# A change to a kernel

A Trainium2 kernel in raw Bass. Each change is traced through the code before it is run; then its result is given, and at the end why.

## The inputs

From the reference program:

~~~python
D_MODEL = 1024
BATCH = 1
SEQ = 256
DEPTH = 1
DEC_BATCH = 8
DEC_SEQ = 1
PAST_LEN = 2048
PAGE_SIZE = 128
SSM_D_INNER = 2 * D_MODEL
SSM_HEADDIM = 64
SSM_HEADS = SSM_D_INNER // SSM_HEADDIM
SSM_GROUPS = 4
SSM_STATE = 128
SSM_CONV = 4
SSM_CHUNK = 128
SSM_CONV_CH = SSM_D_INNER + 2 * SSM_GROUPS * SSM_STATE
ATT_HEADS = 16
ATT_KV_HEADS = 4
ATT_GROUP = ATT_HEADS // ATT_KV_HEADS
ATT_HEAD_DIM = D_MODEL // ATT_HEADS
ATT_Q_DIM = ATT_HEADS * ATT_HEAD_DIM
ATT_KV_DIM = ATT_KV_HEADS * ATT_HEAD_DIM
WINDOW = 128
ROPE_THETA = 10000.0
MEM_LEN = 256
MEM_HEADS = 4
MEM_HEAD_DIM = D_MODEL // MEM_HEADS
MEM_Q_DIM = MEM_HEADS * MEM_HEAD_DIM
MOE_GROUPS = 4
MOE_EXPERTS_PER_GROUP = 8
MOE_EXPERTS = MOE_GROUPS * MOE_EXPERTS_PER_GROUP
MOE_TOP_K = 2
MOE_D_FF = 256
N_BRANCHES = 3
EPS = 1e-6
OFF_Z = N_BRANCHES * D_MODEL
OFF_XBC = OFF_Z + SSM_D_INNER
OFF_DT = OFF_XBC + SSM_CONV_CH
OFF_Q = OFF_DT + SSM_HEADS
OFF_K = OFF_Q + ATT_Q_DIM
OFF_V = OFF_K + ATT_KV_DIM
~~~

The reference program's inputs, by name, type and shape:

~~~text
x_prompt: float32 [1, 256, 1024]
x_sample: float32 [8, 1, 1024]
state_conv: float32 [1, 8, 3, 3072]
state_ssm: float32 [1, 8, 32, 64, 128]
cache_swa_k: float32 [1, 8, 128, 4, 64]
cache_swa_v: float32 [1, 8, 128, 4, 64]
cache_mem_k: float32 [1, 8, 256, 4, 256]
cache_mem_v: float32 [1, 8, 256, 4, 256]
mem_prompt: float32 [1, 256, 1024]
norm1_g: float32 [1, 1024]
w_in: float32 [1, 1024, 10784]
ssm_conv_w: float32 [1, 4, 3072]
ssm_conv_b: float32 [1, 3072]
ssm_dt_bias: float32 [1, 32]
ssm_a_log: float32 [1, 32]
ssm_d: float32 [1, 32]
ssm_norm_g: float32 [1, 2048]
att_q_norm_g: float32 [1, 64]
att_k_norm_g: float32 [1, 64]
att_sink: float32 [1, 16]
mem_norm_g: float32 [1, 1024]
w_mem_kv: float32 [1, 1024, 2048]
mem_q_norm_g: float32 [1, 256]
mem_k_norm_g: float32 [1, 256]
w_br_ssm: float32 [1, 2048, 1024]
w_br_swa: float32 [1, 1024, 1024]
w_br_mem: float32 [1, 1024, 1024]
w_out: float32 [1, 1024, 1024]
norm2_g: float32 [1, 1024]
w_router_group: float32 [1, 1024, 4]
b_router_group: float32 [1, 4]
w_router_expert: float32 [1, 1024, 32]
b_router_expert: float32 [1, 32]
w_exp_gate: float32 [1, 32, 1024, 256]
w_exp_up: float32 [1, 32, 1024, 256]
w_exp_down: float32 [1, 32, 256, 1024]
~~~

## The kernel

This version passes the check below. Parts that the changes do not touch are left out, as marked.

~~~python
from contextlib import ExitStack
import numpy as np
import concourse.bass as bass
from concourse import mybir
P = 128
D_MODEL = 1024
SEQ = 256
BATCH_S = 8
PAST_LEN = 2048
T = SEQ + BATCH_S
KT = D_MODEL // P
D_INNER = 2048
HEADDIM = 64
SSM_HEADS = 32
# ... lines 15 to 23 left out
MEM = 256
# ... lines 25 to 35 left out
OFF_Q = OFF_DT + SSM_HEADS
# ... lines 37 to 40 left out
CW = 256
CHUNK = KT * CW
WBUFS = 3
SLOTS = 32
QUAD = P // SLOTS
QUADS = EXPERTS // QUAD
ALL_ROUNDS = -(-T // SLOTS)
PIECE = KT * D_FF
ALU = mybir.AluOpType
# ... lines 50 to 55 stand in the diff
                  ("ssm_d", XS_T), ("gq", 1), ("gk", 1), ("gmq", 2), ("gmk", 2), ("g2", KT), ("sink_col", 1),
                  ("dt_bias", SSM_HEADS), ("a_log", SSM_HEADS), ("route_b", ROUTES), ("sink", 16)):
    VEC[_name] = (_at, _n)
    _at += _n
# ... lines 60 to 68 left out
MAP = {}
def _place(*names):
    at = 0
    for name, words in names:
        MAP[name] = (at, words)
        at += words
    assert at <= 55200, at
_place(
    ("HN", KT * T),
    ("W", WBUFS * CHUNK),
    ("X", CONV_T * T),
    ("C", CONV_T * T),
    ("Q", 8 * T),
    ("KD", KV * T),
    ("MQ", 8 * T),
    ("VT", 3 * KV * HD),
    ("XD", 2 * D_INNER),
# ... lines 86 to 91 stand in the diff
    ("tab", TAB_W), ("vec", VEC_W),
# ... lines 93 to 104 stand in the diff
        drained = [ctx.enter_context(nc.semaphore(f"drained{i}")) for i in range(8)]
        sems, counts = {}, {}
        def sem(name):
            if name not in sems:
                sems[name] = ctx.enter_context(nc.semaphore(name))
                counts[name] = 0
            return sems[name]
        def at(name, a=0, b=None, rows=P):
            off, n = MAP[name]
            b = n if b is None else b
            return M[0:rows, off + a:off + b]
        def tiles(name, w, a=0, b=None, rows=P):
            return at(name, a, b, rows).rearrange("p (j w) -> p j w", w=w)
        def tab(name, rows=P):
            a, n = TAB[name]
            return at("tab", a, a + n, rows)
        def vec(name, a=0, b=None, rows=P):
            off, n = VEC[name]
            b = n if b is None else b
            return at("vec", off + a, off + b, rows)
# ... lines 125 to 128 left out
        def done(eng, instruction, name):
            s = sem(name)
            counts[name] += 1
            instruction.then_inc(s, 1)
            eng.wait_ge(s, counts[name])
        HN, X, C, Z = tiles("HN", T), tiles("X", T), tiles("C", T), tiles("Z", T)
        Q, KD, MQ, G = tiles("Q", T), tiles("KD", T), tiles("MQ", T), tiles("G", T)
        MK, MV, VT = tiles("MK", MEM), tiles("MV", D_MODEL), tiles("VT", KV * HD)
        XD = tiles("XD", D_INNER)
        DT, DTA, AC, WE = (tiles(n, SSM_HEADS) for n in ("DT", "DTA", "AC", "WE"))
        BT = tiles("BT", 4 * STATE)
        RS, TQ = at("RS"), at("TQ")
        EX = at("EX").rearrange("p (a j b) -> p a j b", a=2, b=BATCH_S)
# ... lines 142 to 156 stand in the diff
        BB = at("S", 2048, 3072)
        SM, PTs = at("XD", 0, 1024), at("XD", 1024, 2048)
        RING = [at("C", 4224, 6272), at("XD", 2048, 4096)]
        EIGHTS = at("SQ", 0, 512).rearrange("p (t b c) -> p t b c", b=BATCH_S, c=BATCH_S)
        FOURS = at("SQ", 512, 1536).rearrange("p (g b c) -> p g b c", g=KV, b=BATCH_S)
        ZEROS = at("SQ", 1536, 1536 + MEM)
        SSM = at("X", 5120, 5504)
        X1 = HN
        mk_at = MAP["MK"][0]
        MERGED = M[:, mk_at:mk_at + 8 * T].rearrange("p (j w) -> p j w", w=T)
        X1SQ = M[:, mk_at + 8 * T:mk_at + 12 * T].rearrange("p (j w) -> p j w", w=T)
        X1G = M[:, mk_at + 12 * T:mk_at + 16 * T].rearrange("p (j w) -> p j w", w=T)
        X1GS = tiles("S", BATCH_S, 160, 224)
        SSQ, RTOK = at("S", 224, 227), at("S", 227, 230)
        WR = at("S", 256, 256 + KT * ROUTES).rearrange("p (k n) -> p k n", n=ROUTES)
        COMB = at("S", 600, 600 + 96).rearrange("p (t e) -> p t e", e=EXPERTS)
        MASK, PLACE = (at("S", a, a + 96).rearrange("p (t e) -> p t e", e=EXPERTS) for a in (700, 800))
        ONE, ONEW = (at("S", a, a + 3 * P).rearrange("p (t j s) -> p t j s", t=3, s=SLOTS) for a in (1600, 2000))
        BACK = at("S", 2400, 2400 + T)
        HTOK = tiles("W", D_MODEL, 0, 3 * D_MODEL)
        HG = tiles("W", P, 3072, 4096)
        DOWNED = at("W", 4096, 5120)
        SG, ACTV = at("W", 5120, 5376), at("W", 5376, 5632)
        ACTT = tiles("W", P, 5632, 5888)
# ... lines 181 to 192 left out
        chunks = []
        def cols(w, c0, n=CW, k0=0):
            return w[k0:k0 + D_MODEL, c0:c0 + n].rearrange("(k p) n -> p k n", p=P)
        for i in range(8):
            chunks.append((("mem", i), [(cols(w_mem, CW * i), 0, CW)]))
        for i in range(12):
            chunks.append((("xbc", i), [(cols(w_in, OFF_XBC + CW * i), 0, CW)]))
        chunks.append((("dt", 0), [(cols(w_in, OFF_DT, SSM_HEADS), 0, SSM_HEADS)]))
        for i in range(2):
            chunks.append((("kd", i), [(cols(w_in, OFF_K + HD * (2 * i + g), HD), P * g + HD * twice, HD)
                                       for g in range(2) for twice in range(2)]))
        chunks.append((("v", 0), [(cols(w_in, OFF_V), 0, CW)]))
        for i in range(4):
            chunks.append((("q", i), [(cols(w_in, OFF_Q + CW * i), 0, CW)]))
        for i in range(4):
            chunks.append((("mq", i), [(cols(w_in, OFF_MQ + CW * i), 0, CW)]))
        for i in range(8):
            chunks.append((("z", i), [(cols(w_in, OFF_Z + CW * i), 0, CW)]))
        for i in range(12):
            chunks.append((("gate", i), [(cols(w_in, OFF_GATE + CW * i), 0, CW)]))
        for i in range(4):
            chunks.append((("swa", i), [(cols(ins["w_br_swa"], CW * i), 0, CW)]))
            chunks.append((("memb", i), [(cols(ins["w_br_mem"], CW * i), 0, CW)]))
        for i in range(4):
            chunks.append((("ssma", i), [(cols(ins["w_br_ssm"], CW * i), 0, CW)]))
            chunks.append((("ssmb", i), [(cols(ins["w_br_ssm"], CW * i, CW, D_MODEL), 0, CW)]))
        for i in range(4):
# ... lines 220 to 227 stand in the diff
        def by_rounds(eng, experts):
            eng.wait_ge(sem("worst_ready"), 1)
            fullest = eng.value_load(worst[0:1, 0:1])
            with eng.If(fullest <= SLOTS):
                experts(1)
            with eng.Else():
                experts(ALL_ROUNDS)
        def steps(eng, rounds, body):
            with eng.Fori(0, QUADS // 2) as it:
                for b in range(2):
# ... lines 238 to 240 left out
                    else:
                        with eng.Fori(0, rounds) as r:
                            body(b, q, q * rounds + r)
        def wait_filled(eng, name):
            bank, n = place[name]
            eng.wait_ge(filled[bank], n + 1)
            return psum[bank]
        def wait_drained(eng, name):
            bank, n = place[name]
            eng.wait_ge(drained[bank], n + 1)
# ... lines 251 to 254 left out
        def _(pe):
# ... lines 256 to 258 left out
            def opened(name, bank):
                n = uses[bank]
                uses[bank] += 1
                place[name] = (bank, n)
                if n:
                    pe.wait_ge(drained[bank], n)
                return psum[bank]
            def full(mm, name):
                mm.then_inc(filled[place[name][0]], 1)
            def next_proj(name):
                ring[0] += 1
                return opened(name, (ring[0] - 1) % ring_banks[0])
            def arrive(name):
                n = number[name]
                pe.wait_ge(chunk_in[n % WBUFS], chunk_value[n])
                return chunk(n)
            def feature_tile(name, w, c, x, n, chunk_name):
                bank = next_proj(name)
                for k in range(KT):
                    mm = pe.matmul(bank[:, 0:n], w[:, k, P * c:P * (c + 1)], x[:, k, 0:n],
# ... lines 279 to 288 stand in the diff
                    mm = pe.matmul(b[:, 0:n], ones if weights is None else weights, sq[:, first + k, 0:n],
                                   start=(k == 0), stop=(k == n_tiles - 1))
                full(mm, name)
            pe.wait_ge(sem("tables_in"), 32)
            pe.wait_ge(sem("mem_squared"), 1)
            squares("ss_mem", 4, MSQ, 0, KT, MEM)
            pe.wait_ge(sem("x_squared"), 1)
# ... lines 296 to 322 stand in the diff
            b = next_proj("dt")
            for t, rows in enumerate((P, P, BATCH_S)):
                for k in range(KT):
                    mm = pe.matmul(b[0:rows, 32 * t:32 * t + 32], HN[:, k, P * t:P * t + rows], w[:, k, :],
                                   start=(k == 0), stop=(k == KT - 1))
# ... lines 328 to 336 stand in the diff
                for k in range(KT):
                    mm = pe.matmul(b[0:rows, 0:CW], HN[:, k, P * t:P * t + rows], w[:, k, :],
                                   start=(k == 0), stop=(k == KT - 1))
# ... lines 340 to 348 stand in the diff
                    pe.matmul(b[:, 0:32], tab("causal")[:, 0:P], DTA[:, 0, :], start=True, stop=True)
                    pe.matmul(b[:, 32:64], ones, DTA[:, 0, :], start=True, stop=False)
                    pe.matmul(b[:, 32:64], tab("causal")[:, 0:P], DTA[:, 1, :], start=False, stop=True)
                    pe.matmul(b[:, 64:96], ones, DTA[:, 0, :], start=True, stop=False)
                    full(pe.matmul(b[:, 64:96], ones, DTA[:, 1, :], start=False, stop=True), "acum")
                    pe.wait_ge(sem("dt_expanded"), 1)
                    b = opened("ex", 4)
                    for a, src in enumerate((DTX, DAX)):
                        for j in range(XS_T):
                            c0 = (a * XS_T + j) * BATCH_S
                            mm = pe.matmul(b[:, c0:c0 + BATCH_S], src[:, P * j:P * (j + 1)], ident[0:8, 0:8],
# ... lines 360 to 368 stand in the diff
                    if j < 4:
                        for half in range(2):
                            b = opened(("xtok", half, j), 3 + half)
                            for q in range(4):
                                mm = pe.transpose(b[:, P * q:P * (q + 1)], C[:, 4 * j + q, P * half:P * (half + 1)],
                                                  ident)
                            full(mm, ("xtok", half, j))
                    if j == 4:
                        for half in range(2):
                            b = opened(("btok", half), 5 + half)
                            for q in range(4):
                                mm = pe.transpose(b[:, P * q:P * (q + 1)], C[:, XS_T + q, P * half:P * (half + 1)],
                                                  ident)
                            full(mm, ("btok", half))
                        for a in range(2):
                            b = opened(("sbc", a), 3 + a)
                            for q in range(4):
                                mm = pe.transpose(b[0:8, P * q:P * (q + 1)], C[:, XS_T + 4 * a + q, SEQ:T], ident)
                            full(mm, ("sbc", a))
                    if j == 5:
                        for g in range(4):
                            b = opened(("cb", g), 3 + g)
                            pe.matmul(b[:, 0:SEQ], C[:, XS_T + g, 0:P], C[:, XS_T + 4 + g, 0:SEQ],
# ... lines 392 to 407 left out
                D = tiles("S", 3 * P, 1536 * (u % 2), 1536 * (u % 2 + 1))
# ... lines 409 to 512 left out
            def sample_swa_scores(part):
                ring_arrives(8 + part)
                pe.wait_ge(sem("new_key"), part + 1)
# ... lines 516 to 680 left out
            def experts(rounds):
                def body(buf, q, n):
# ... lines 683 to 690 left out
                    pe.wait_ge(sem("tile_added"), n * KT + 2)
# ... lines 692 to 713 left out
                    for half in range(2):
                        for f in range(FF_T):
                            for j in range(QUAD):
                                mm = pe.matmul(psum[2 + half][SLOTS * j:SLOTS * (j + 1), :],
                                               ACTT[:, f, SLOTS * j:SLOTS * (j + 1)],
                                               piece("down", buf, j)[:, f, 512 * half:512 * (half + 1)],
                                               start=(f == 0), stop=(f == 1))
                        mm.then_inc(sem(f"down_filled{half}"), 1)
                    pe.wait_ge(sem("back_ready"), n + 1)
                    for m in range(KT):
                        if m % 4 == 0:
                            pe.wait_ge(sem(f"down_stored{m // 4}"), n + 1)
                        pe.wait_ge(sem("tile_added"), n * KT + (m + 1))
# ... lines 727 to 731 left out
        def _(sp):
            sp.dma_start(MT, ins["memT"]).then_inc(sem("mem_in"), 16)
            sp.dma_start(at("tab"), ins["tables"]).then_inc(sem("tables_in"), 16)
            sp.dma_start(at("vec"), ins["vectors"]).then_inc(sem("tables_in"), 16)
            sp.dma_start(XT, ins["xT"]).then_inc(sem("x_in"), 16)
            def load_chunk(n):
# ... lines 738 to 744 stand in the diff
                for src, c0, width in parts:
                    if name == ("dt", 0):
                        off = MAP["W"][0] + CHUNK * (n % WBUFS)
                        dst = M[:, off:off + KT * width].rearrange("p (k n) -> p k n", n=width)
                    else:
                        dst = chunk(n)[:, :, c0:c0 + width]
                    sp.dma_start(dst, src).then_inc(chunk_in[n % WBUFS], 16)
            def load_ring(r):
                dst = RING[r % 2]
                if r == 0:
                    for g in range(4):
                        wait_filled(sp, ("cb", g))
                    for a in range(2):
                        wait_filled(sp, ("sbc", a))
                        wait_filled(sp, ("btok", a))
                elif r == 1:
                    wait_filled(sp, ("state", 3))
                elif r == 11:
                    wait_filled(sp, "s_scores")
                else:
                    sp.wait_ge(sem("ring_used"), r - 1 if r < 11 else r - 2)
                if r in (10, 11):
                    sp.wait_ge(sem(f"s_k_out{r - 10}"), 16)
                if r < 8:
                    src = ins["mem_kT"][r]
                elif r < 10:
                    src = ins["swa_kT"][r - 8]
                elif r < 18:
                    src = ins["mem_v"][r - 10]
                else:
                    src = ins["swa_v"]
                sp.dma_start(dst, src).then_inc(sem(f"ring_in{r % 2}"), 16)
            def new_values():
                sp.wait_ge(sem("ring_in0"), 160)
                wait_drained(sp, ("v", 2))
# ... lines 780 to 793 left out
            def load_piece(kind, e, q, j):
                src = ins[f"w_exp_{kind}"][e].rearrange("(k p) f -> p k f", p=P)
                sp.dma_start(piece(kind, q, j), src).then_inc(
                    {"gate": gate_in[q % 2], "up": up_in, "down": down_in}[kind], 16)
            for n in range(number[("swa", 0)], len(chunks)):
# ... lines 799 to 802 left out
                if name == ("memb", 0):
                    wait_filled(sp, "s_back")
                    wait_filled(sp, ("mo", 3))
                    sp.wait_ge(sem("s_v_out"), 16)
                    sp.wait_ge(sem("samples_done"), 1)
                    for b in range(2):
                        sp.wait_ge(sem(f"s_ssm_out{b}"), 16 * BATCH_S // 2)
                    load_piece("gate", 0, 0, 0)
                    load_piece("gate", 1, 0, 1)
                elif name == ("swa", 1):
                    load_piece("gate", 2, 0, 2)
                    sp.dma_start(HN, ins["xT"]).then_inc(sem("x_again"), 16)
# ... lines 815 to 820 left out
                elif name == ("ssmb", 1):
                    wait_filled(sp, ("swa", 7))
                    wait_filled(sp, ("memb", 7))
                    load_piece("up", 2, 0, 2)
                    load_piece("up", 3, 0, 3)
                elif name == ("ssmb", 2):
                    load_piece("down", 0, 0, 0)
                    wait_filled(sp, "ss_y")
# ... lines 829 to 831 left out
            sp.wait_ge(sem("merged"), 8)
# ... lines 833 to 835 left out
            def experts(rounds):
                def up_down(q, buf):
                    sp.wait_ge(sem("up_filled"), q * rounds)
                    for j in range(QUAD):
                        load_piece("up", q * QUAD + j, buf, j)
                    sp.wait_ge(sem("down_filled1"), q * rounds)
                    for j in range(QUAD):
                        load_piece("down", q * QUAD + j, buf, j)
                with sp.Fori(0, QUADS // 2 - 1) as it:
                    for b in range(1, 3):
                        q = it * 2 + b
                        sp.wait_ge(sem("gate_filled"), q * rounds)
# ... lines 848 to 851 left out
                sp.wait_ge(sem("tile_added"), 2 + KT * QUADS * rounds)
            by_rounds(sp, experts)
            sp.dma_start(outs["yT"], X1).then_inc(sem("y_out"), 16)
# ... lines 855 to 872 stand in the diff
                pool.dma_start(HS[b % 2], ins["state_ssm"][b].rearrange("(j p) n -> p j n", p=P)
                               ).then_inc(sem(f"state_in{b % 2}"), 16)
            pool.wait_ge(sem("conv_active"), 3)
# ... lines 876 to 878 left out
            pool.dma_start(outs["p_swa_kT"], KD[0:64, :, P:SEQ]).then_inc(sem("p_k_out"), 16)
            for g in range(4):
                wait_drained(pool, ("state", g))
            pool.dma_start(outs["p_ssm"].rearrange("(j p) n -> p j n", p=P),
                           at("S", 0, 2048).rearrange("p (j n) -> p j n", n=STATE)).then_inc(sem("p_ssm_out"), 16)
            def store_state(b):
                pool.wait_ge(sem("state_new"), b + 1)
                pool.dma_start(outs["s_ssm"][b].rearrange("(j p) n -> p j n", p=P), HS[b % 2]
# ... lines 887 to 893 left out
            for b in range(BATCH_S):
# ... lines 895 to 900 left out
                if b == 2:
                    for part in range(2):
                        pool.wait_ge(sem("new_key"), part + 1)
                        pool.dma_start(outs["s_swa_kT"][part], RING[part][0:64, :]).then_inc(sem(f"s_k_out{part}"), 16)
            pool.wait_ge(sem("ring_in0"), 160 + 16 * BATCH_S)
            pool.dma_start(outs["s_swa_v"], RING[0]).then_inc(sem("s_v_out"), 16)
            pool.wait_ge(sem("samples_done"), 1)
            pool.dma_start(WR, ins["w_router"].rearrange("(k p) n -> p k n", p=P)).then_inc(sem("router_in"), 16)
            for name, n in (("p_mem_out", 32), ("p_v_out", 16), ("conv_out", 16), ("p_k_out", 16), ("p_ssm_out", 16),
# ... lines 910 to 912 left out
        def _(act):
            a = nc.scalar
            def evac(name, dst, n, rows=P, src=None):
                b = wait_filled(act, name)
                drains(a.activation(dst, b[0:rows, 0:n] if src is None else src(b), ACT.Copy), name)
            def rstd(name, dst, width, n):
                b = wait_filled(act, name)
                a.preload_act_table_set("natural_log_exp_and_others")
# ... lines 921 to 939 stand in the diff
                act.wait_ge(sem("convolved"), batch + 1)
                v = C[:, 8 * batch:8 * (batch + 1), :]
# ... lines 942 to 957 stand in the diff
            done(act, a.activation(E1, E1, ACT.Exp), "dt_exp")
            act.wait_ge(sem("dt_one_plus"), 1)
            done(act, a.activation(L1, U1, ACT.Ln), "dt_ln")
            a.activation(at("S", 384, 384 + 32), vec("a_log"), ACT.Exp).then_inc(sem("a_exp"), 1)
            act.wait_ge(sem("dta"), 1)
# ... lines 963 to 968 stand in the diff
            a.activation(QSQ, Q, ACT.Square).then_inc(sem("qk_squared"), 1)
            act.wait_ge(sem("to_end"), 1)
# ... lines 971 to 976 stand in the diff
                    for k in range(2):
                        evac(("sbc", k), SBC[:, 512 * k:512 * (k + 1)], 512, 8)
            for i in range(42):
                if i < 40:
                    evac(("zg", i), Z[:, i, :] if i < 16 else G[:, i - 16, :], T)
                if i < 8:
                    act.wait_ge(sem("segments"), i + 1)
                    D = at("S", 1536 * (i % 2), 1536 * (i % 2 + 1))
                    a.activation(D, D, ACT.Exp).then_inc(sem("decay_exp"), 1)
                if i < 12:
                    if i:
                        act.wait_ge(sem("qk_ready"), i)
                    rstd(("qk_ss", i), RS, HD, T)
                if i == 9:
                    wait_filled(act, ("qk_ss", 7))
                    wait_drained(act, ("mq", 7))
                    a.activation(QSQ, MQ, ACT.Square).then_inc(sem("mq_squared"), 1)
                if 10 <= i < 14:
# ... lines 995 to 997 left out
                    evac(("state", g), at("S", 512 * g, 512 * (g + 1)), 512)
# ... lines 999 to 1014 left out
                if 14 <= i < 22:
                    u = i - 14
                    width = P * (u % 2 + 1)
# ... lines 1018 to 1042 left out
                if i == 28:
                    wait_drained(act, ("zg", 15))
                    a.activation(at("Z"), at("Z"), ACT.Silu).then_inc(sem("z_active"), 1)
                if i == 31:
                    act.wait_ge(sem("y_gated"), 1)
                    a.activation(Z[:, :, 0:SEQ], C[:, 0:XS_T, 0:SEQ], ACT.Square).then_inc(sem("y_squared"), 1)
# ... lines 1049 to 1059 left out
                if i == 38:
                    b = wait_filled(act, "s_back")
                    for dt in range(2):
                        dst = MQ.rearrange("p (h dt) t -> p h dt t", dt=2)[:, :, dt, SEQ:T]
                        src = b[:, P * dt:P * (dt + 1)].rearrange("p (h c) -> p h c", h=MEM_H)[:, :, 0:BATCH_S]
                        a.activation(dst, src, ACT.Copy)
                    for hh in range(2):
                        rows = slice(64 * hh, 64 * (hh + 1))
                        dst = Q[rows, :, SEQ:T].rearrange("p (g j) b -> p g j b", j=2)
# ... lines 1069 to 1075 left out
            a.activation(Z[:, :, SEQ:T], C[:, 0:XS_T, SEQ:T], ACT.Square).then_inc(sem("y_squared"), 1)
            a.activation(at("G"), at("G"), ACT.Sigmoid).then_inc(sem("gates_active"), 1)
# ... lines 1078 to 1087 left out
            for t, rows in enumerate((P, P, BATCH_S)):
                for half in range(2):
                    name = ("htok", t, half)
                    b = wait_filled(act, name)
                    drains(a.activation(HTOK[0:rows, t, 512 * half:512 * (half + 1)], b[0:rows, :], ACT.Copy,
# ... lines 1093 to 1095 left out
            done(act, a.activation(at("S", 1112, 1115), at("S", 1112, 1115), ACT.Exp), "route_exp")
            def experts(rounds):
                def body(buf, q, n):
                    act.wait_ge(sem("gathered0"), n + 1)
                    a.activation(HG[:, 0:4, :].rearrange("p k s -> p (k s)"), psum[4][:, :], ACT.Copy
# ... lines 1101 to 1104 left out
                    a.activation(DOWNED[:, 0:512], psum[2][:, :], ACT.Copy).then_inc(sem("down_stored0"), 1)
# ... lines 1106 to 1108 left out
        def _(dve):
# ... lines 1110 to 1113 left out
            def normed(out, x, r, gain, n, name):
                for k in range(KT):
                    last = v.scalar_tensor_tensor(out[:, k, 0:n], x[:, k, 0:n], vec(gain, k, k + 1), r,
                                                  ALU.mult, ALU.mult)
# ... lines 1118 to 1127 stand in the diff
                    t = MK[:, 2 * h + dt, :]
                    last = v.scalar_tensor_tensor(t, t, vec("gmk", dt, dt + 1), RSM[:, h, :], ALU.mult, ALU.mult)
            last.then_inc(sem("mk_ready"), 1)
            def tap(j, k):
                a_, _n = VEC["conv_w"]
                return at("vec", a_ + CONV_T * k + j, a_ + CONV_T * k + j + 1)
            def conv(batch):
                js = range(8 * batch, 8 * (batch + 1))
                wait_drained(dve, ("xbc", js[-1]))
                wait_drained(dve, ("xbc", js[-2]))
                wait_drained(dve, ("xbc", js[-3]))
                for j in js:
                    last = v.tensor_scalar(C[:, j, 0:SEQ], X[:, j, 0:SEQ], tap(j, 3), vec("conv_b", j, j + 1),
                                           ALU.mult, ALU.add)
                link(last)
                for back in range(1, CONV_TAPS):
                    for j in js:
                        last = v.scalar_tensor_tensor(C[:, j, back:SEQ], X[:, j, 0:SEQ - back], tap(j, 3 - back),
                                                      C[:, j, back:SEQ], ALU.mult, ALU.add)
                    link(last)
                cs, xs_ = C[:, js[0]:js[-1] + 1, SEQ:T], X[:, js[0]:js[-1] + 1, SEQ:T]
                tmp = at("S", 512, 512 + 64).rearrange("p (j b) -> p j b", b=BATCH_S)
# ... lines 1150 to 1152 left out
                dve.wait_ge(sem("hist_in"), 16)
# ... lines 1154 to 1164 left out
            done(dve, v.tensor_copy(NEWC[:, :, 24:27], X[:, :, SEQ - 3:SEQ]), "new_conv")
# ... lines 1166 to 1178 left out
            link(v.tensor_scalar(at("S", 448, 544), U1, -1.0, None, ALU.add))
            link(v.tensor_scalar(at("S", 544, 640), at("S", 448, 544), 0.0, None, ALU.is_equal))
            link(v.tensor_tensor(at("S", 448, 544), at("S", 448, 544), at("S", 544, 640), ALU.add))
            link(v.reciprocal(at("S", 448, 544), at("S", 448, 544)))
            dve.wait_ge(sem("dt_ln"), 1)
            link(v.tensor_tensor(L1, L1, at("S", 544, 640), ALU.add))
            link(v.tensor_tensor(L1, L1, E1, ALU.mult))
            link(v.tensor_tensor(L1, L1, at("S", 448, 544), ALU.mult))
            link(v.tensor_scalar(R0, R0, 0.0, None, ALU.max))
            link(v.tensor_tensor(at("DT"), R0, L1, ALU.add))
            dve.wait_ge(sem("a_exp"), 1)
# ... lines 1190 to 1195 stand in the diff
            link(v.tensor_copy(at("AC"), b[:, 0:64]))
            drains(v.tensor_tensor(WE, each(b[:, 64:96], 2), AC, ALU.subtract), "acum")
            wait_drained(dve, "acum")
# ... lines 1199 to 1206 left out
            link(v.tensor_tensor(XS, C[:, 0:XS_T, SEQ:T], EX[:, 0, :, :], ALU.mult))
            for j in range(4):
                for half in range(2):
                    b = wait_filled(dve, ("xtok", half, j))
                    drains(v.tensor_tensor(XD[:, half, 512 * j:512 * (j + 1)].rearrange("p (h d) -> p h d", d=HEADDIM),
                                           b[:, :].rearrange("p (h d) -> p h d", d=HEADDIM),
                                           over(DT[:, half, 8 * j:8 * (j + 1)], HEADDIM), ALU.mult),
                           ("xtok", half, j))
# ... lines 1215 to 1221 left out
                D = tiles("S", 3 * P, 1536 * (u % 2), 1536 * (u % 2 + 1))
# ... lines 1223 to 1238 left out
                D = tiles("S", 3 * P, 1536 * (u % 2), 1536 * (u % 2 + 1))
# ... lines 1240 to 1247 left out
            def rotate(j):
                src = Q[:, j, :] if j < 8 else KD[:, j - 8, :]
                b = wait_filled(dve, ("qk_rot", j))
                drains(v.tensor_tensor(TQ, b[:, 0:T], tab("sin"), ALU.mult), ("qk_rot", j))
# ... lines 1252 to 1257 left out
            def swa_max(u):
                g, blk = u // 2, u % 2
                width = P * (blk + 1)
# ... lines 1261 to 1277 left out
            def swa_probs(u):
                width = P * (u % 2 + 1)
# ... lines 1280 to 1327 left out
            for i in range(40):
# ... lines 1329 to 1371 left out
                if i in (21, 22):
                    part = i - 21
                    dve.wait_ge(sem(f"ring_in{part}"), 16 * 5)
# ... lines 1375 to 1421 left out
            for i in range(4):
                for c in range(2):
                    m = 2 * i + c
                    b = wait_filled(dve, ("swa", m))
                    drains(v.tensor_tensor(MERGED[:, m, :], b[:, 0:T], G[:, 8 + m, :], ALU.mult), ("swa", m))
                for c in range(2):
                    m = 2 * i + c
                    b = wait_filled(dve, ("memb", m))
                    drains(v.tensor_tensor(TQ, b[:, 0:T], G[:, 16 + m, :], ALU.mult), ("memb", m))
# ... lines 1431 to 1433 left out
            for m in range(8):
                b = wait_filled(dve, ("ssm", m))
                drains(v.tensor_tensor(TQ, b[:, 0:T], RS, ALU.mult), ("ssm", m))
# ... lines 1437 to 1519 left out
            def experts(rounds):
                def body(buf, q, n):
# ... lines 1522 to 1545 left out
                    for m in range(KT):
                        dve.wait_ge(sem("tile_filled"), n * KT + (m + 1))
# ... lines 1548 to 1582 left out
def _layout(inp):
# ... lines 1584 to 1592 left out
    parts = {
# ... lines 1594 to 1623 left out
_OUTS = {
# ... lines 1625 to 1647 left out
def kernel(**inputs):
# ... lines 1649 to 1652 left out
    ins = {n: nc.dram_tensor(f"in_{n}", a.shape, mybir.dt.from_np(a.dtype), kind="ExternalInput").ap()
           for n, a in arrays.items()}
    outs = {n: nc.dram_tensor(f"out_{n}", s, F32, kind="ExternalOutput").ap() for n, s in _OUTS.items()}
# ... lines 1656 to 1658 left out
~~~

## The check

Each version is built for the chip and then run in the instruction-level simulator with its race detector on. The run must end, and the outputs must be finite and agree with the reference within bounds. A version can fail by a data race, a semaphore race, a deadlock, NaN or inf, wrong values, a read of memory that it has not written, or a refusal by the build. The simulator fills memory that was never written with NaN and refuses most reads of bytes that still belong to an earlier tile.

## Change 1, to the kernel above

~~~diff
--- before.py
+++ after.py
@@ -50,6 +50,7 @@
 ACT = mybir.ActivationFunctionType
 AX = mybir.AxisListType
 F32 = mybir.dt.float32
+F32R = mybir.dt.float32r
 VEC = {}
 _at = 0
 for _name, _n in (("g1", KT), ("gmem", KT), ("conv_w", CONV_TAPS * CONV_T), ("conv_b", CONV_T), ("ssm_g", XS_T),
@@ -86,6 +87,7 @@
     ("pad", 32),
     ("Z", XS_T * T),
     ("G", 24 * T),
+    ("SQ", 512 + 1024 + MEM),
     ("MK", 8 * MEM),
     ("MV", 2 * D_MODEL),
     ("S", 3072),
@@ -93,12 +95,32 @@
     ("DT", 3 * SSM_HEADS), ("DTA", 3 * SSM_HEADS), ("AC", 2 * SSM_HEADS), ("WE", 2 * SSM_HEADS),
     ("BT", 2 * 4 * STATE), ("RS", T), ("TQ", T), ("EX", 2 * XS_T * BATCH_S), ("XS", XS_T * BATCH_S),
     ("ST", 64),
-    ("SQ", 512 + 1024 + MEM),
 )
 def build_program(nc, ins, outs):
     ctx = ExitStack()
     with ctx:
         top = max(a + n for a, n in MAP.values())
+        named = {}
+        def under_name(off, words, dtype=F32R):
+            key = (off, words, dtype)
+            if key not in named:
+                with ExitStack() as until_named:
+                    name = f"at{off}_{words}_{'r' if dtype == F32R else 'f'}"
+                    if off:
+                        until_named.enter_context(nc.sbuf_tensor(name + "_ahead", [P, off], F32))
+                    named[key] = until_named.enter_context(nc.sbuf_tensor(name, [P, words], dtype))
+            return named[key]
+        at_s, at_g, at_c, at_xd, at_x, at_z, at_hn, at_w = (
+            MAP[n][0] for n in ("S", "G", "C", "XD", "X", "Z", "HN", "W"))
+        raw_weights = under_name(at_w, WBUFS * CHUNK, F32)
+        XN, MNN = under_name(at_hn, KT * T, F32), under_name(at_c, KT * MEM, F32)
+        x_high, x_low = under_name(at_z, KT * T), under_name(at_z + KT * T, KT * T)
+        m_high, m_low = under_name(at_xd, KT * MEM), under_name(at_xd + KT * MEM, KT * MEM)
+        twin_high = under_name(at_g + 5928, 2 * KT * P)
+        twin_low = under_name(at_s + 1024, 2 * KT * P)
+        twins_c = under_name(at_c + 2112, 4 * KT * P)
+        for off in (at_xd, at_xd + 1024, at_xd + 2048, at_xd + 3072, at_x + 5120, at_g):
+            under_name(off, KT * P)
         M = ctx.enter_context(nc.sbuf_tensor("M", [P, top], F32))
         psum = [ctx.enter_context(nc.psum_tensor(f"bank{i}", [P, 512], F32)) for i in range(8)]
         filled = [ctx.enter_context(nc.semaphore(f"filled{i}")) for i in range(8)]
@@ -142,15 +164,21 @@
         XS = tiles("XS", BATCH_S)
         ident = tab("ident")
         ones = tab("ones")
-        XT, XSQ = tiles("Z", T, 0, 8 * T), tiles("Z", T, 8 * T, 16 * T)
+        XT, XSQ = tiles("X", T, 0, 8 * T), tiles("X", T, 8 * T, 16 * T)
         MT, MSQ = tiles("G", MEM, 0, 2048), tiles("G", MEM, 2048, 4096)
-        MN = tiles("XD", MEM, 0, 2048)
+        MN = tiles("C", MEM, 0, 2048)
+        def by_tiles(tensor, w):
+            return tensor[:, :].rearrange("p (j w) -> p j w", w=w)
+        HN_SPLIT = by_tiles(x_high, T), by_tiles(x_low, T)
+        MN_SPLIT = by_tiles(m_high, MEM), by_tiles(m_low, MEM)
+        def low_part(eng, low, x, high):
+            return eng.tensor_tensor(low, x, high.bitcast(F32), ALU.subtract)
         RSM = tiles("G", MEM, 4096, 5120)
         NEWC = at("G", 0, 27 * CONV_T).rearrange("p (j k) -> p j k", k=27)
         HIST = at("G", 648, 648 + 24 * CONV_T).rearrange("p (j b k) -> p j b k", b=BATCH_S, k=3)
         CB = tiles("G", 3 * P, 1224, 2760)
         KSQ, QSQ = tiles("G", T, 2760, 3816), tiles("G", T, 3816, 5928)
-        DTX, DAX = at("Z", 0, 2048, 8), at("Z", 2048, 4096, 8)
+        DTX, DAX = at("XD", 0, 2048, 8), at("XD", 2048, 4096, 8)
         SBC = at("X", 4096, 5120, 8)
         HS = [at("X", 2048 * i, 2048 * (i + 1)).rearrange("p (j n) -> p j n", n=STATE) for i in range(2)]
         T2 = at("S", 0, 2048)
@@ -220,8 +248,61 @@
             chunks.append((("out", i), [(cols(ins["w_out"], CW * i), 0, CW)]))
         number = {name: n for n, (name, _) in enumerate(chunks)}
         chunk_in = [sem(f"chunk_in{i}") for i in range(WBUFS)]
+        chunk_value, seen = {}, [0] * WBUFS
+        for n, (_, parts) in enumerate(chunks):
+            seen[n % WBUFS] += 16 * len(parts)
+            chunk_value[n] = seen[n % WBUFS]
+        split_use = {}
         def chunk(n):
             return tiles("W", CW, CHUNK * (n % WBUFS), CHUNK * (n % WBUFS + 1))
+        split_number = {}
+        for name, _ in chunks:
+            if name[0] in ("mem", "xbc", "kd", "q", "mq"):
+                split_number[name] = len(split_number)
+        SPLIT = list(split_number)
+        DVE_LOWS = 8
+        stay = [(at_g + 5928, at_s + 1024), (at_g + 5928 + 1024, at_s + 2048)]
+        assert stay[1][0] + 1024 <= MAP["SQ"][0] + MAP["SQ"][1]
+        part_places, held_before, last_at = [], [], {}
+        for half in range(2 * len(SPLIT)):
+            name = SPLIT[half // 2]
+            if name[0] == "mem" or (name[0] == "xbc" and name[1] < 6):
+                pairs = stay + [(at_c + 2112, at_c + 3136), (at_c + 4160, at_c + 5184)]
+            elif name[0] in ("xbc", "kd"):
+                pairs = stay + [(at_xd, at_xd + 1024), (at_xd + 2048, at_xd + 3072)]
+            else:
+                pairs = stay + [(at_x + 5120, at_g)]
+            pair = pairs[(half - 2 * split_number["q", 0]) % len(pairs)]
+            part_places.append(pair)
+            held_before.append(last_at.get(pair))
+            last_at[pair] = half
+        def part_at(off):
+            for tensor, start in ((twin_high, at_g + 5928), (twin_low, at_s + 1024)):
+                if start <= off < start + 2 * KT * P:
+                    return tensor, off - start
+            if at_c + 2112 <= off < at_c + 2112 + 4 * KT * P:
+                return twins_c, off - at_c - 2112
+            return named[off, KT * P, F32R], 0
+        def w_whole(name):
+            out = []
+            for first, second in zip(*(part_places[2 * split_number[name] + c] for c in range(2))):
+                tensor, o = part_at(first)
+                step = second - first
+                out.append(tensor[:, :].rearrange("p (i w) -> p i w", w=KT * P)[:, o // (KT * P)::step // (KT * P), :])
+            return out
+        def w_split(name, c):
+            out = []
+            for off in part_places[2 * split_number[name] + c]:
+                tensor, o = part_at(off)
+                out.append(tensor[:, o:o + KT * P].rearrange("p (k n) -> p k n", n=P))
+            return out
+        def low_made(m, c):
+            if m < DVE_LOWS and c == 1:
+                return sem("lows_by_vector"), m + 1
+            return sem(f"low_ready{c}"), m + 1 - DVE_LOWS * c
+        def raw_half(name, c):
+            o = CHUNK * (number[name] % WBUFS)
+            return raw_weights[:, o:o + CHUNK].rearrange("p (k n) -> p k n", n=CW)[:, :, P * c:P * (c + 1)]
         place, uses, last_use = {}, [0] * 8, {}
         gate_in = [sem(f"gate_in{b}") for b in range(2)]
         up_in, down_in = sem("up_in"), sem("down_in")
@@ -279,10 +360,16 @@
                                    start=(k == 0), stop=(k == KT - 1))
                 full(mm, name)
                 last_use[chunk_name] = name
-            chunk_value, seen = {}, [0] * WBUFS
-            for n, (_, parts) in enumerate(chunks):
-                seen[n % WBUFS] += 16 * len(parts)
-                chunk_value[n] = seen[n % WBUFS]
+            def split_tile(name, c, x, n, chunk_name):
+                pe.wait_ge(*low_made(split_number[chunk_name], c))
+                bank = next_proj(name)
+                high, low = w_split(chunk_name, c)
+                for k in range(KT):
+                    for i, (w, x_) in enumerate(((high, x[0]), (high, x[1]), (low, x[0]))):
+                        mm = pe.matmul(bank[:, 0:n], w[:, k, :], x_[:, k, 0:n],
+                                       start=(k + i == 0), stop=(k == KT - 1 and i == 2))
+                full(mm, name)
+                split_use[chunk_name, c] = name
             def squares(name, bank, sq, first, n_tiles, n, weights=None):
                 b = opened(name, bank)
                 for k in range(n_tiles):
@@ -296,27 +383,30 @@
             squares("ss_x", 3, XSQ, 0, KT, T)
             pe.wait_ge(sem("mem_normed"), 1)
             for i in range(4):
-                w = arrive(("mem", i))
                 for c in range(2):
-                    feature_tile(("mk", 2 * i + c), w, c, MN, MEM, ("mem", i))
+                    split_tile(("mk", 2 * i + c), c, MN_SPLIT, MEM, ("mem", i))
             for i in range(4):
-                w = arrive(("mem", 4 + i))
+                whole = w_whole(("mem", 4 + i))
+                for c in range(2):
+                    pe.wait_ge(*low_made(split_number["mem", 4 + i], c))
                 for mt in range(2):
                     name = ("mv", i, mt)
                     b = next_proj(name)
                     for k in range(KT):
-                        mm = pe.matmul(b[:, 0:CW], MN[:, k, P * mt:P * (mt + 1)], w[:, k, :],
-                                       start=(k == 0), stop=(k == KT - 1))
+                        for part, (x_, w) in enumerate(((0, 0), (0, 1), (1, 0))):
+                            mm = pe.matmul(b[:, 0:CW], MN_SPLIT[x_][:, k, P * mt:P * (mt + 1)],
+                                           whole[w][:, :, P * k:P * (k + 1)],
+                                           start=(k + part == 0), stop=(k == KT - 1 and part == 2))
                     full(mm, name)
-                    last_use[("mem", 4 + i)] = name
+                    for c in range(2):
+                        split_use[("mem", 4 + i), c] = name
             pe.wait_ge(sem("mk_squared"), 1)
             for h in range(MEM_H):
                 squares(("ss_mk", h), 3 + h, MSQ, 2 * h, 2, MEM)
             pe.wait_ge(sem("x_normed"), 1)
             for i in range(12):
-                w = arrive(("xbc", i))
                 for c in range(2):
-                    feature_tile(("xbc", 2 * i + c), w, c, HN, T, ("xbc", i))
+                    split_tile(("xbc", 2 * i + c), c, HN_SPLIT, T, ("xbc", i))
             arrive(("dt", 0))
             off = MAP["W"][0] + CHUNK * (number[("dt", 0)] % WBUFS)
             w = M[:, off:off + KT * SSM_HEADS].rearrange("p (k n) -> p k n", n=SSM_HEADS)
@@ -328,9 +418,8 @@
             full(mm, "dt")
             last_use[("dt", 0)] = "dt"
             for i in range(2):
-                w = arrive(("kd", i))
                 for c in range(2):
-                    feature_tile(("kd", 2 * i + c), w, c, HN, T, ("kd", i))
+                    split_tile(("kd", 2 * i + c), c, HN_SPLIT, T, ("kd", i))
             w = arrive(("v", 0))
             for t, rows in enumerate((P, P, BATCH_S)):
                 b = next_proj(("v", t))
@@ -340,9 +429,8 @@
                 full(mm, ("v", t))
                 last_use[("v", 0)] = ("v", t)
             for i in range(4):
-                w = arrive(("q", i))
                 for c in range(2):
-                    feature_tile(("q", 2 * i + c), w, c, HN, T, ("q", i))
+                    split_tile(("q", 2 * i + c), c, HN_SPLIT, T, ("q", i))
                 if i == 1:
                     pe.wait_ge(sem("dta"), 1)
                     b = opened("acum", 3)
@@ -360,9 +448,8 @@
                                            start=True, stop=True)
                     full(mm, "ex")
             for i in range(4):
-                w = arrive(("mq", i))
                 for c in range(2):
-                    feature_tile(("mq", 2 * i + c), w, c, HN, T, ("mq", i))
+                    split_tile(("mq", 2 * i + c), c, HN_SPLIT, T, ("mq", i))
                     j = 2 * i + c
                     if j == 0:
                         pe.wait_ge(sem("conv_active"), 3)
@@ -738,7 +825,10 @@
                 name, parts = chunks[n]
                 if n >= WBUFS:
                     held = chunks[n - WBUFS][0]
-                    if held[0] == "ssma":
+                    if held in split_number:
+                        for c in range(2):
+                            sp.wait_ge(*low_made(split_number[held], c))
+                    elif held[0] == "ssma":
                         sp.wait_ge(sem("ssma_used"), held[1] + 1)
                     else:
                         wait_filled(sp, last_use[held])
@@ -855,18 +945,30 @@
             sp.wait_ge(sem("y_out"), 16)
         @block.gpsimd
         def _(pool):
+            def lows(first, end):
+                for m in range(first, end):
+                    for c in range(1 if m < DVE_LOWS else 2):
+                        pool.wait_ge(sem(f"high_ready{c}"), m + 1)
+                        high, low = w_split(SPLIT[m], c)
+                        low_part(nc.gpsimd, low, raw_half(SPLIT[m], c), high).then_inc(sem(f"low_ready{c}"), 1)
+            pool.wait_ge(sem("mem_normed"), 1)
+            pool.dma_start(HIST, ins["histT"]).then_inc(sem("hist_in"), 16)
+            lows(0, 12)
             pool.wait_ge(sem("mk_ready"), 1)
             pool.dma_start(outs["p_mem_kT"], MK).then_inc(sem("p_mem_out"), 16)
-            pool.dma_start(HIST, ins["histT"]).then_inc(sem("hist_in"), 16)
+            lows(12, 14)
             for i in range(4):
-                for mt in range(2):
-                    wait_drained(pool, ("mv", i, mt))
+                for c in range(2):
+                    wait_drained(pool, ("mv", i, c))
             pool.dma_start(outs["p_mem_v"], MV).then_inc(sem("p_mem_out"), 16)
+            lows(14, 22)
+            lows(22, 23)
+            pool.wait_ge(sem("new_conv"), 1)
+            pool.dma_start(outs["newconvT"], NEWC).then_inc(sem("conv_out"), 16)
+            lows(23, len(SPLIT))
             for t in range(3):
                 wait_drained(pool, ("v", t))
             pool.dma_start(outs["p_swa_v"], VT[:, 1, :]).then_inc(sem("p_v_out"), 16)
-            pool.wait_ge(sem("new_conv"), 1)
-            pool.dma_start(outs["newconvT"], NEWC).then_inc(sem("conv_out"), 16)
             def load_state(b):
                 if b >= 2:
                     pool.wait_ge(sem(f"s_ssm_out{b % 2}"), 16 * (b // 2))
@@ -921,19 +1023,38 @@
                 drains(a.activation(dst, b[:, 0:n], ACT.Ln, scale=1.0 / width, bias=EPS), name)
                 wait_drained(act, name)
                 done(act, a.activation(dst, dst, ACT.Exp, scale=-0.5), "rstd")
+            halves_made = [0]
+            def highs(end):
+                while halves_made[0] < min(end, 2 * len(SPLIT)):
+                    half = halves_made[0]
+                    name, c = SPLIT[half // 2], half % 2
+                    n = number[name]
+                    act.wait_ge(chunk_in[n % WBUFS], chunk_value[n])
+                    if held_before[half] is not None:
+                        before = held_before[half]
+                        wait_filled(act, split_use[SPLIT[before // 2], before % 2])
+                    if name == ("q", 1) and c == 0:
+                        act.wait_ge(sem("new_conv"), 1)
+                        act.wait_ge(sem("conv_out"), 16)
+                    a.activation(w_split(name, c)[0], raw_half(name, c), ACT.Copy).then_inc(sem(f"high_ready{c}"), 1)
+                    halves_made[0] += 1
             act.wait_ge(sem("mem_in"), 16)
             a.activation(MSQ, MT, ACT.Square).then_inc(sem("mem_squared"), 1)
             act.wait_ge(sem("x_in"), 16)
             a.activation(XSQ, XT, ACT.Square).then_inc(sem("x_squared"), 1)
+            highs(1)
             rstd("ss_mem", TQ[:, 0:MEM], D_MODEL, MEM)
             rstd("ss_x", RS, D_MODEL, T)
+            highs(4)
             for j in range(8):
                 evac(("mk", j), MK[:, j, :], MEM)
+                highs(j + 4)
             wait_drained(act, ("mk", 7))
             a.activation(MSQ, MK, ACT.Square).then_inc(sem("mk_squared"), 1)
             for i in range(4):
                 for mt in range(2):
                     evac(("mv", i, mt), MV[:, mt, CW * i:CW * (i + 1)], CW)
+                    highs(8 + 2 * i + 2 * mt + 4)
             for h in range(MEM_H):
                 rstd(("ss_mk", h), RSM[:, h, :], MEM_D, MEM)
             def silu_conv(batch):
@@ -942,16 +1063,19 @@
                 a.activation(v, v, ACT.Silu).then_inc(sem("conv_active"), 1)
             for j in range(CONV_T):
                 evac(("xbc", j), X[:, j, :], T)
+                highs(16 + j + 4)
                 if j == 13:
                     silu_conv(0)
                 if j == 21:
                     silu_conv(1)
             for j in range(KV):
                 evac(("kd", j), KD[:, j, :], T)
+                highs(min(40 + j + 4, 44))
             wait_drained(act, ("kd", 3))
             a.activation(KSQ, KD, ACT.Square).then_inc(sem("qk_squared"), 1)
             for t, rows in enumerate((P, P, BATCH_S)):
                 evac(("v", t), VT[0:rows, t, :], CW, rows)
+            highs(46)
             act.wait_ge(sem("dt_minus_abs"), 1)
             a.preload_act_table_set("natural_log_exp_and_others")
             E1, U1, L1 = (at("S", 96 * i, 96 * (i + 1)) for i in range(1, 4))
@@ -963,6 +1087,7 @@
             a.activation(at("S", 416, 448, 8), DTA[0:8, 2, :], ACT.Exp).then_inc(sem("da_exp"), 1)
             for j in range(8):
                 evac(("q", j), Q[:, j, :], T)
+                highs(44 + j + 3)
                 if j == 1:
                     silu_conv(2)
             wait_drained(act, ("q", 7))
@@ -971,6 +1096,7 @@
             a.activation(WE, WE, ACT.Exp).then_inc(sem("end_decay"), 1)
             for j in range(8):
                 evac(("mq", j), MQ[:, j, :], T)
+                highs(52 + j + 3)
                 if j == 4:
                     for half in range(2):
                         evac(("btok", half), BT[:, half, :], 512)
@@ -1118,10 +1244,20 @@
                 last.then_inc(sem(name), 1)
             dve.wait_ge(sem("mem_in"), 16)
             dve.wait_ge(sem("rstd"), 1)
-            normed(MN, MT, TQ[:, 0:MEM], "gmem", MEM, "mem_normed")
+            normed(MN, MT, TQ[:, 0:MEM], "gmem", MEM, "mem_scaled")
+            dve.wait_ge(sem("mem_scaled"), 1)
+            done(dve, v.tensor_copy(m_high[:, :], MNN[:, :]), "mem_high")
+            low_part(v, m_low[:, :], MNN[:, :], m_high[:, :]).then_inc(sem("mem_normed"), 1)
             dve.wait_ge(sem("x_in"), 16)
             dve.wait_ge(sem("rstd"), 2)
-            normed(HN, XT, RS, "g1", T, "x_normed")
+            normed(HN, XT, RS, "g1", T, "x_scaled")
+            dve.wait_ge(sem("x_scaled"), 1)
+            done(dve, v.tensor_copy(x_high[:, :], XN[:, :]), "x_high")
+            low_part(v, x_low[:, :], XN[:, :], x_high[:, :]).then_inc(sem("x_normed"), 1)
+            for m in range(DVE_LOWS):
+                dve.wait_ge(sem("high_ready1"), m + 1)
+                high, low = w_split(SPLIT[m], 1)
+                low_part(v, low, raw_half(SPLIT[m], 1), high).then_inc(sem("lows_by_vector"), 1)
             for h in range(MEM_H):
                 dve.wait_ge(sem("rstd"), 3 + h)
                 for dt in range(2):
@@ -1190,6 +1326,7 @@
             link(v.tensor_tensor(DTA, DT, each(AEXP, 3), ALU.mult))
             done(dve, v.tensor_scalar(at("DTA"), at("DTA"), -1.0, None, ALU.mult), "dta")
             dve.wait_ge(sem("da_exp"), 1)
+            wait_filled(dve, ("kd", 3))
             link(v.tensor_copy(DTX.rearrange("p (h d) -> p h d", d=HEADDIM), over(DT[0:8, 2, :], HEADDIM)))
             done(dve, v.tensor_copy(DAX.rearrange("p (h d) -> p h d", d=HEADDIM), over(DAS, HEADDIM)), "dt_expanded")
             b = wait_filled(dve, "acum")
~~~

### Trace

1. Hunks in order.
 - F32R is added. SQ moves between G and MK.
 - `under_name` makes aliases of M's bytes.
 - XT/XSQ move to X, MN to C, and DTX/DAX to XD.
 - Split tables (`part_places`, `held_before`) are added.
 - PE gets `split_tile` with three products per k.
 - SP releases W slots by `low_made`. Pool gets `lows` and reordered stores. ACT gets `highs`.
 - DVE makes the x and mem splits and eight lows, and waits on ("kd", 3).

2. Addresses in words: HN 0, W 2112, X 8256, C 14592, Q 20928, KD 23040, MQ 24096, VT 26208, XD 26976, pad 31072, Z 31104, G 35328, SQ 41664, MK 43456, MV 45504, S 47552. The total is unchanged. MERGED and X1G still run MK, MV, S without a break, because SQ went in front of MK. `stay[1][0] + 1024` is 43304, below SQ's end at 43456.

3. Does each alias land on M's bytes? `under_name` takes `[P, off]`, then the tensor, and releases both before M is allocated. With a stack allocator from the same base, the alias starts at `off`. Every offset is a multiple of 8 words (41256 = 8·5157, 16704, 13376, 48576), so 32-byte padding shifts nothing. Keys differ by (off, words, dtype), so names are distinct. `part_at` finds every offset, and X+5120 and G are in `named`.

4. Operands. Both matmul operands are F32R, and their writers (ACT Copy, DVE copy, Pool and DVE subtract) write tensors declared F32R. `low_part` reads the high through `bitcast(F32)`. Pool touches SBUF only. `w_whole` for mem 4 (halves 8, 9) gives twin_high `[0::1]`, two blocks. For mem 5 it gives twins_c `[0::2]` and `[1::2]`, so blocks 0,2 and 1,3. The rhs is [128, 2, 128] for 256 output columns. start falls only on the first product and stop only on the last.

5. Are moved inputs overwritten too early? XT and XSQ lie in X 0..4224. The first X evacuation waits for ("xbc", 0), which PE issues after `x_normed` and after ss_x; both readers have ended. MN in C 0..2048 is read only by DVE before `mem_normed`, and conv(0) follows on DVE. HIST lands on old MT bytes, and Pool now waits for `mem_normed`; ACT's square of MT precedes that through ss_mem.

6. W slots. ACT waits `chunk_value[n]`, copies the high, and increments. The low maker waits that and reads the same raw half. SP reloads after both lows, so both raw readers are covered. For m below 8, c=1 uses `lows_by_vector` m+1. For m=8, c=1 uses `low_ready1` 1, which is Pool's first such increment. The last, m=29, c=1, uses 22, matching 30 minus 8.

7. Part reuse, first trips. 44 is a multiple of 4, so pairs cycle by half%4. `highs(1)` and `highs(4)` make halves 0..3 with no predecessor. After mk 0, half 4 waits mk 0. After mk 7, half 10 waits mk 6. After mv(0,0), half 11 waits mk 7, so mem 5 is complete. After mv(0,1), halves 12 and 13 wait mv(0,1), already filled. After mv(3,1), halves 18 and 19 wait mv(3,1). No wait asks for a product needing a later high.

8. Middle. Half 30 is the first in XD over m_high, and `held_before` is None. It is reached at xbc j=11, after ACT evacuated ("mv", 3, 1), so PE has left MN_SPLIT. The C pairs serve xbc 0..5 (tiles 0..11), and conv(1) waits for xbc 13..15 drained, so no conv write meets them. At kd j=0, half 43 waits half 39, which is filled.

9. Last trips. The q and mq pairs go by three. Half 46 (q 1, c=0) takes X+5120 and G. ACT waits `new_conv` and `conv_out`, which covers NEWC and its DMA; the conv calls are not printed, but the NEWC copy outside conv stands after its definition. Could this deadlock? Pool reaches conv_out after `lows(22, 23)`, needing halves 44 and 45, made by `highs(46)` before the dt chain. It closes. Afterwards half 46+j waits tile q(j-1), and the mq calls reach 60.

10. Pool's order: `lows(0, 12)` needs halves up to 23, reached at xbc j=4 with lows already available. mk_ready comes from DVE after its eight lows (half 15, made at mv(1,1)). Between the later lows, mv drained and new_conv depend on no later low. Finally, p_v_out moves behind every low, and PE's mq steps do not need that store.

11. DTX/DAX in XD: PE last reads weight parts there at kd 3, and `wait_filled(dve, ("kd", 3))` closes it. XD is then overwritten by the xtok products. DVE reads EX for XS first, and EX comes from the `ex` product, whose matmuls read DTX and DAX.

12. Z holds x_high and x_low until mq 7. ACT writes Z after zg is filled, which is later in PE order; the Trainium skill says matmuls finish in program order. HN itself stays intact for dt, v and later projections.

13. S tail: half 59 (mq 7) is relative 15, 15%3=0, so its low sits at S 1024..2048. The decay buffer D for u=0 is S 0..1536. Does DVE write D before mq 7 finishes? `segments(u)` and its waits are left out; ACT consumes D only in the zg loop, after evacuating mq 7. Likewise the first writes of EIGHTS, FOURS and ZEROS, which overlap SQ 0..1640, are left out. The dt scratch ends at 640 and the conv tmp at 576, clear of S 1024.

14. Values: hi·hi + hi·lo + lo·hi drops only the lo·lo term, so the result stays near fp32.

15. Forecast: a pass. The riskiest new access is the high and low pair laid over X+5120 and G, closed by `act.wait_ge(sem("conv_out"), 16)`. The remaining exposure is a data race on S or SQ through unprinted lines, with alias naming a smaller doubt.

Verdict before the run: it passes the check (chance of passing: 73 in 100).

### Result

The version read memory that it had not written, or went out of bounds.

~~~text
RuntimeError: Attempt to read data for sbuf tensor at2112_6144_f (id: 7) accessed memory that's potentially conflicting with
  - M (line 124, 
~~~

## Trying a fix

The message, cut after M's line, refuses a read through `at2112_6144_f`. The numbers 2112 and 6144 belong to `raw_weights`: W's offset and WBUFS * CHUNK words. Line 124 is where M is allocated. The weight DMAs write these bytes through M (`chunk(n)`), so they belong to M when `highs(1)` reads them through `raw_half` under the other name. Landing on the same address, as trace step 3 shows, does not transfer ownership. The change's `raw_weights` line set this off. `XN` and `MNN` repeat the slip: `normed` writes HN and MN through M, then DVE reads the aliases. A repair must read under the writer's name. Reading through M serves all three places and leaves the DMAs and plain matmul chunks alone; the F32R parts are written and read through the same tensors.

~~~diff
--- before.py
+++ after.py
@@ -113,6 +113,4 @@
         at_s, at_g, at_c, at_xd, at_x, at_z, at_hn, at_w = (
             MAP[n][0] for n in ("S", "G", "C", "XD", "X", "Z", "HN", "W"))
-        raw_weights = under_name(at_w, WBUFS * CHUNK, F32)
-        XN, MNN = under_name(at_hn, KT * T, F32), under_name(at_c, KT * MEM, F32)
         x_high, x_low = under_name(at_z, KT * T), under_name(at_z + KT * T, KT * T)
         m_high, m_low = under_name(at_xd, KT * MEM), under_name(at_xd + KT * MEM, KT * MEM)
@@ -302,6 +300,5 @@
             return sem(f"low_ready{c}"), m + 1 - DVE_LOWS * c
         def raw_half(name, c):
-            o = CHUNK * (number[name] % WBUFS)
-            return raw_weights[:, o:o + CHUNK].rearrange("p (k n) -> p k n", n=CW)[:, :, P * c:P * (c + 1)]
+            return chunk(number[name])[:, :, P * c:P * (c + 1)]
         place, uses, last_use = {}, [0] * 8, {}
         gate_in = [sem(f"gate_in{b}") for b in range(2)]
@@ -1247,12 +1244,12 @@
             normed(MN, MT, TQ[:, 0:MEM], "gmem", MEM, "mem_scaled")
             dve.wait_ge(sem("mem_scaled"), 1)
-            done(dve, v.tensor_copy(m_high[:, :], MNN[:, :]), "mem_high")
-            low_part(v, m_low[:, :], MNN[:, :], m_high[:, :]).then_inc(sem("mem_normed"), 1)
+            done(dve, v.tensor_copy(m_high[:, :], at("C", 0, KT * MEM)), "mem_high")
+            low_part(v, m_low[:, :], at("C", 0, KT * MEM), m_high[:, :]).then_inc(sem("mem_normed"), 1)
             dve.wait_ge(sem("x_in"), 16)
             dve.wait_ge(sem("rstd"), 2)
             normed(HN, XT, RS, "g1", T, "x_scaled")
             dve.wait_ge(sem("x_scaled"), 1)
-            done(dve, v.tensor_copy(x_high[:, :], XN[:, :]), "x_high")
-            low_part(v, x_low[:, :], XN[:, :], x_high[:, :]).then_inc(sem("x_normed"), 1)
+            done(dve, v.tensor_copy(x_high[:, :], at("HN")), "x_high")
+            low_part(v, x_low[:, :], at("HN"), x_high[:, :]).then_inc(sem("x_normed"), 1)
             for m in range(DVE_LOWS):
                 dve.wait_ge(sem("high_ready1"), m + 1)
~~~

Raw weights, HN and MN are now read through M, which wrote them. Shapes are equal: 128 columns of a chunk, 2112 words of HN, 2048 of C. No semaphore count or address moves. The F32R parts keep one name for writer and reader, and later M writes should take the bytes back. The remaining risk is a fault that this early refusal hid, chiefly a left-out access to S or SQ, or an M read over bytes last written by an alias. Chance of passing: 66 in 100.

The patched version was refused by the build.

~~~text
DOES NOT COMPILE: (TensorTensor: I-4749)Source Kernel "kernel:"File "kernel.py",line 173 [INTERNAL_ERROR] [NCC_IBIR228] State buffer allocation failed: total size of tensors that need to be allocated in state buffer to execute I-4749 exceeds state buffer per-partition capacity.
Total accessed bytes per partition: 237028
Tensor details:
M: 220636 Bytes per Partition and total of: 28241408 Bytes in SB
at41256_2048_r: 8192 Bytes per Partition and total of: 1048576 Bytes in SB
at48576_2048_r: 8192 Bytes per Partition and total of: 1048576 Bytes in SB
SB partition size: 229376
[cut]
~~~

### A second try, on top of the first

The build refuses the patched version before simulation, so the first patch fell short: it cured ownership the wrong way, and whether its cause was right stays untested. For one TensorTensor the build adds every named tensor whole: M 220636 + `at41256_2048_r` 8192 + `at48576_2048_r` 8192 = 237028 (eight over the plain sum), above 229376. The first patch put M into `low_part` beside `twin_high` and `twin_low`. The splits of `x_high`/`x_low` and `m_high`/`m_low`, and ACT's copy into the 16384-byte `twins_c`, exceed it too. The repair must therefore keep M out of the split instructions and move the writers to the aliases: split chunks' DMAs write `raw_weights`, `normed` writes `MNN` and `XN`. HN is still read through M later, so one in-place copy hands it back.

~~~diff
--- before.py
+++ after.py
@@ -113,4 +113,6 @@
         at_s, at_g, at_c, at_xd, at_x, at_z, at_hn, at_w = (
             MAP[n][0] for n in ("S", "G", "C", "XD", "X", "Z", "HN", "W"))
+        raw_weights = under_name(at_w, WBUFS * CHUNK, F32)
+        XN, MNN = under_name(at_hn, KT * T, F32), under_name(at_c, KT * MEM, F32)
         x_high, x_low = under_name(at_z, KT * T), under_name(at_z + KT * T, KT * T)
         m_high, m_low = under_name(at_xd, KT * MEM), under_name(at_xd + KT * MEM, KT * MEM)
@@ -165,5 +167,5 @@
         XT, XSQ = tiles("X", T, 0, 8 * T), tiles("X", T, 8 * T, 16 * T)
         MT, MSQ = tiles("G", MEM, 0, 2048), tiles("G", MEM, 2048, 4096)
-        MN = tiles("C", MEM, 0, 2048)
+        MN = MNN[:, :].rearrange("p (j w) -> p j w", w=MEM)
         def by_tiles(tensor, w):
             return tensor[:, :].rearrange("p (j w) -> p j w", w=w)
@@ -299,6 +301,9 @@
                 return sem("lows_by_vector"), m + 1
             return sem(f"low_ready{c}"), m + 1 - DVE_LOWS * c
+        def raw_chunk(n):
+            o = CHUNK * (n % WBUFS)
+            return raw_weights[:, o:o + CHUNK].rearrange("p (k n) -> p k n", n=CW)
         def raw_half(name, c):
-            return chunk(number[name])[:, :, P * c:P * (c + 1)]
+            return raw_chunk(number[name])[:, :, P * c:P * (c + 1)]
         place, uses, last_use = {}, [0] * 8, {}
         gate_in = [sem(f"gate_in{b}") for b in range(2)]
@@ -835,5 +840,5 @@
                         dst = M[:, off:off + KT * width].rearrange("p (k n) -> p k n", n=width)
                     else:
-                        dst = chunk(n)[:, :, c0:c0 + width]
+                        dst = (raw_chunk(n) if name in split_number else chunk(n))[:, :, c0:c0 + width]
                     sp.dma_start(dst, src).then_inc(chunk_in[n % WBUFS], 16)
             def load_ring(r):
@@ -1244,12 +1249,13 @@
             normed(MN, MT, TQ[:, 0:MEM], "gmem", MEM, "mem_scaled")
             dve.wait_ge(sem("mem_scaled"), 1)
-            done(dve, v.tensor_copy(m_high[:, :], at("C", 0, KT * MEM)), "mem_high")
-            low_part(v, m_low[:, :], at("C", 0, KT * MEM), m_high[:, :]).then_inc(sem("mem_normed"), 1)
+            done(dve, v.tensor_copy(m_high[:, :], MNN[:, :]), "mem_high")
+            low_part(v, m_low[:, :], MNN[:, :], m_high[:, :]).then_inc(sem("mem_normed"), 1)
             dve.wait_ge(sem("x_in"), 16)
             dve.wait_ge(sem("rstd"), 2)
-            normed(HN, XT, RS, "g1", T, "x_scaled")
+            normed(by_tiles(XN, T), XT, RS, "g1", T, "x_scaled")
             dve.wait_ge(sem("x_scaled"), 1)
-            done(dve, v.tensor_copy(x_high[:, :], at("HN")), "x_high")
-            low_part(v, x_low[:, :], at("HN"), x_high[:, :]).then_inc(sem("x_normed"), 1)
+            done(dve, v.tensor_copy(x_high[:, :], XN[:, :]), "x_high")
+            done(dve, low_part(v, x_low[:, :], XN[:, :], x_high[:, :]), "x_low")
+            v.tensor_copy(at("HN"), XN[:, :]).then_inc(sem("x_normed"), 1)
             for m in range(DVE_LOWS):
                 dve.wait_ge(sem("high_ready1"), m + 1)
~~~

Each split source now has one name for writer and reader, and no split instruction names M. `normed` and the HN copy name M beside at most 8448 bytes: 229084, under 229376 even with a few bytes added. The copy waits for `x_low`, and `x_normed` follows it, so PE reads HN under M. Risks are the check's treatment of a copy between two names of the same bytes, and S or SQ accesses in left-out lines that the early failures hid. Chance of passing: 66 in 100.

The patched version passed the check.

The pass confirms the mismatch of names and the size limit; it does not test the HN copy alone, nor was it run on a chip. The patch only quiets the check: the same bytes hold the same values. It also orders more than change 1 did: `x_normed` now follows a copy that the split xbc products do not read; a separate semaphore before dt would mend that. "must therefore" is too strong: a smaller M would also fit.

## Why change 1 failed

The deciding rule is the check's refusal of most reads of bytes that belong to another tensor: for most reads, bytes last written under one name may not be read under an overlapping one. It comes from the stated check, as the first message and the pass bear it out. Before the change these lines were protected because writer and reader both used `M`.

The second rule comes from the build's refusal: one instruction may not name tensors whose whole sizes add up to more than a partition, even where they overlap. The failing version kept within it because its split instructions named aliases and not `M`.

A chip would likely have read the right data: the Trainium skill's SBUF page makes an operand a start address with steps and counts, and `chunk_in` orders the read after the load.

The trace in hindsight. Step 3 stopped short: its addresses hold, but it asked "does each alias land on M's bytes?" and took equal addresses as enough. It never asked, for each alias, under which name the bytes were last written. Step 4 checked declared types only for the split parts. Step 6 called both raw readers "covered", which settles order but not ownership.

Listing writer and reader names side by side shows three aliases written only through `M`: `raw_weights`, `MNN` and `XN`. The high and low parts are written and read under their own aliases, and they stay in the patched version.

Step 5 said MN is read only by DVE without noticing that the read goes through `MNN`. Step 7 has a slip that did not decide the run: after mk 0 the call is `highs(j + 4)` with j = 0, which makes nothing because halves 0..3 exist already, so half 4 is made after mk 1, where it waits for mk 0.

Step 15 named "alias naming a smaller doubt" and left it untested. Its forecast of a pass was wrong, and the access it called riskiest, the pair over X+5120 and G, was not the fault. The race on S or SQ that it feared did not show: the patched version keeps that layout and passes.

To carry over. When a change lays a second named SBUF tensor over a live one, list for each read through either name the last writer and the name it wrote under; matching addresses and semaphores do not satisfy this checker. Before renaming an operand, add up the whole sizes of the tensors that its instruction names.
